# A change to a kernel

A Trainium2 kernel in raw Bass. Each change is traced through the code before it is run; then its result is given, and at the end why.

## The inputs

From the reference program:

~~~python
D_MODEL = 1024
BATCH = 1
SEQ = 256
DEPTH = 1
CHUNK = 64
MEM_LEN = 256
CONV_DIM = D_MODEL
CONV_WIDTH = 3
SB_HEADS = 16
SB_HEAD_DIM = 64
SB_DIM = SB_HEADS * SB_HEAD_DIM
SB_BLOCK = 128
X_HEADS = 4
X_HEAD_DIM = 256
X_DIM = X_HEADS * X_HEAD_DIM
N_BRANCH = 3
D_FF = 4 * D_MODEL
EPS = 1e-6
IN_SPLITS = [CONV_DIM, CONV_DIM, CONV_DIM, SB_DIM, SB_DIM, SB_DIM, X_DIM, N_BRANCH * D_MODEL]
IN_COLS = int(sum(IN_SPLITS))
DEPTH_2 = 2
FOX_HEADS = 8
FOX_HEAD_DIM = 64
FOX_WIDTH = FOX_HEADS * FOX_HEAD_DIM
RET_HEADS = 4
RET_HEAD_DIM = 128
RET_WIDTH = RET_HEADS * RET_HEAD_DIM
MIX_WIDTH = FOX_WIDTH + RET_WIDTH
IN_COLS_2 = 3 * FOX_WIDTH + FOX_HEADS + 4 * RET_WIDTH
D_FF_2 = 4 * D_MODEL
Q_BLOCK = 128
RET_CHUNK = 128
ROPE_BASE = 10000.0
LN_EPS = 1e-5
GN_EPS = 1e-5
DEEPNORM_ALPHA = (2 * DEPTH_2) ** 0.25
DEEPNORM_BETA = (8 * DEPTH_2) ** -0.25
_drawn_inputs = setup_inputs
def setup_inputs(seed=0):
    out = dict(first_inputs(seed))
    for name, value in second_inputs(seed + 1).items():
        if name != "x":
            out[name + "_2"] = value
    return out
def setup_inputs(seed=0):
    import zlib
    import numpy as np
    out = dict(_drawn_inputs(seed))
    spreads = {}
    factors = {'g_mix': 2.689,
     'g_mem': 8.0,
     'q_norm_g': 8.0,
     'k_norm_g': 8.0,
     'g_mlp': 3.034,
     'ret_gn_g_2': 8.0}
    for name, (base, spread) in spreads.items():
        noise = np.random.default_rng([zlib.crc32(name.encode()), seed]).standard_normal(out[name].shape)
        drawn = base * np.exp(spread * noise) if base else spread * noise
        out[name] = __import__('jax').numpy.asarray(drawn.astype(out[name].dtype))
    for name, factor in factors.items():
        out[name] = (out[name] * factor).astype(out[name].dtype)
    return out
~~~

## The kernel

This version passes the check below. Parts that the changes do not touch are left out, as marked.

~~~python
import numpy as np
import concourse.bass as bass
from concourse import mybir
from contextlib import ExitStack
F32 = mybir.dt.float32
F32R = mybir.dt.float32r
ALU = mybir.AluOpType
ACT = mybir.ActivationFunctionType
AX = mybir.AxisListType
P = 128
D = 1024
T = 256
KT = D // P
FF = 4 * D
HALF = KT * 256
LAYERS = 2
EPS_RMS, EPS_LN, EPS_GN = 1e-6, 1e-5, 1e-5
# ... lines 18 to 26 left out
LFV, LF, LFQ, LFK, LRQ, LRK, LRV, LRG, LWO, LFFN = 0, 2, 4, 5, 8, 10, 12, 14, 16, 20
HALVES2 = 52
EVACS1, EVACS2 = 60, 15
FOX_HEADS, RET_HEADS = 8, 4
# ... lines 31 to 37 stand in the diff
class Steps:
    def __init__(self, eng, sem, base=0):
        self.eng, self.sem, self.base, self.n = eng, sem, base, 0
    def mark(self, ins):
        ins.then_inc(self.sem, 1)
        self.n += 1
    def settle(self):
        self.eng.wait_ge(self.sem, self.base + self.n)
def build(nc, mem_t, x_t, x, w1, w2, wf, rows1, rows2, par1, par2, con1, con2, out):
    with ExitStack() as ctx:
        def sb(name, shape, dt=F32):
            return ctx.enter_context(nc.sbuf_tensor(name, shape, dt))
        def sem(name):
            return ctx.enter_context(nc.semaphore(name))
# ... lines 52 to 55 left out
        R_hi, R_lo = sb("R_hi", [P, KT, T], F32R), sb("R_lo", [P, KT, T], F32R)
        Q_hi, Q_lo = sb("Q_hi", [P, KT, T], F32R), sb("Q_lo", [P, KT, T], F32R)
# ... lines 58 to 61 left out
        soft = sb("soft", [P, 2, 384])
        staged = sb("staged", [P, 2, 512])
        sqh = sb("sqh", [P, 2, 512])
        rs = sb("rs", [P, 3, T])
        cst = sb("cst", [P, CONSTS1])
# ... lines 67 to 73 stand in the diff
        past = cst[:, C_PAST:C_PAST + P]
        one_col = cst[:, C_ONE:C_ONE + 1]
        qs, ks = B1, B2
# ... lines 77 to 84 left out
        X = B2[:, :, :].rearrange("p a t -> p (a t)").rearrange("p (m n) -> p m n", m=2)
# ... lines 86 to 93 left out
        fq, fk = B1[:, 0:4, :], B1[:, 4:8, :]
        b3 = B3[:, :, :].rearrange("p a t -> p (a t)")
        fv = b3[:, 0:1024].rearrange("p (m n) -> p m n", m=2)
        rv = b3[:, 1024:2048].rearrange("p (m n) -> p m n", m=2)
        b4 = B4[:, :, :].rearrange("p a t -> p (a t)")
        inner = b4[:, 0:1536].rearrange("p (h n) -> p h n", h=4)
        rott = b4[:, 1536:2048].rearrange("p (h n) -> p h n", h=2)
        rq, rk = B5[:, 0:4, :], B5[:, 4:8, :]
        rg, ro = B6[:, 0:4, :], B6[:, 4:8, :]
        gsq, gr0 = B1[:, 0:4, :], B1[:, 4:8, :]
        gv, ga = B5[:, 0:4, :], B5[:, 4:8, :]
        rsig = sqh[:, :, :].rearrange("p a n -> p (a n)").rearrange("p (h n) -> p h n", h=4)
        con = B7[:, :, :].rearrange("p a t -> p (a t)")
        cos_b = con[:, C_COS:C_COS + T].unsqueeze(1).to_broadcast([P, 2, T])
        sin_b = con[:, C_SIN:C_SIN + T].unsqueeze(1).to_broadcast([P, 2, T])
# ... lines 109 to 116 stand in the diff
        aps = ctx.enter_context(nc.psum_tensor("aps", [P, 4, 512], F32))
        raw_loaded = [sem("raw_loaded0"), sem("raw_loaded1")]
        names = """in_loaded0 in_loaded1 mem_loaded x_loaded par_loaded con_loaded lpar_loaded out_stored
            hi_ready lo_ready gemm_done evac act_step dve_step pads
            nsq nsum nvar nlog nrow nt nhi nlo resid acc_ready sqsum rows_loaded
            t_sq t_var t_log t_z t_tr
            up_tr
            staged_free conv_y cv_hi cv_lo
            sb_z sb_sp sb_soft sb_lb sb_t sb_arg sb_e sb_a sb_o sb_ohi sb_olo
# ... lines 126 to 132 stand in the diff
        def acc(m, cp):
            return aps[:, 2 * m + cp, :]
        def wo_acc(m, cp):
            return gps[:, ((1, 2), (3, 0))[m][cp], :]
# ... lines 137 to 144 left out
        def up_bank(par_, a):
            return gps[:, (2 * par_ + a + 1) % 4, :]
        def evac_count(l):
            return l + 1 if l < 2 else max(l, 3)
        def raw_slot(l):
            return l % 2
# ... lines 151 to 157 stand in the diff
        def _(sp):
            def load(h0, l, src, first=False, n=HALF):
                if not first:
# ... lines 161 to 178 left out
            sp.dma_start(X, x.rearrange("(m p) d -> p m d", p=P)).then_inc(s["x_loaded"], 16)
# ... lines 180 to 186 left out
            sp.dma_start(g_mlp, rows1[0:1, :].to_broadcast([P, D])).then_inc(s["rows_loaded"], 16)
# ... lines 188 to 191 left out
            for ly in range(LAYERS):
# ... lines 193 to 208 left out
                sp.dma_start(lpar[:, :], par2[ly]).then_inc(s["lpar_loaded"], 16)
# ... lines 210 to 226 left out
            for m in range(2):
                for j in range(2):
                    sp.wait_ge(s["t_z"], 4 * (N_LN + 2 * LAYERS - 2) + 2 * m + j + 1)
# ... lines 230 to 233 left out
        def _(act):
            st = Steps(act, s["act_step"])
            def split(h0, l, n=HALF, start=False):
                act.wait_ge(raw_loaded[raw_slot(l)], raw_count(h0, l))
                if not start:
                    act.wait_ge(s["gemm_done"], h0 + (l - 3))
# ... lines 240 to 246 left out
            def two(ap):
                return ap.rearrange("p (a t) -> p a t", a=2)
            def evac(dst, src, done, scale=1.0):
                act.wait_ge(s["gemm_done"], done)
                act.activation(dst, src, ACT.Copy, scale=scale).then_inc(s["evac"], 1)
            def rsqrt_start(v, tmp, r0, done):
                st.mark(act.activation(tmp, v, ACT.Ln))
                st.settle()
                act.activation(r0, tmp, ACT.Exp, scale=-0.5).then_inc(done, 1)
# ... lines 256 to 276 left out
            def mlp_norm():
                for m in range(2):
                    for j in range(2):
                        act.wait_ge(s["resid"], 2 * m + j + 1)
                        act.activation(dump[:, j, :], chunk(X, m, j), ACT.Square, scale=1.0 / 32,
                                       accum_out=stats[:, m, 20 + j:21 + j]).then_inc(s["t_sq"], 1)
# ... lines 283 to 289 left out
            def up(h, l, uu, par_, a, fresh=False):
                act.wait_ge(s["gemm_done"], h + (l + 1))
# ... lines 292 to 299 left out
            def up_relu(h0, l0, ub, m):
                act.wait_ge(s["gemm_done"], h0 + (l0 + m + 1))
# ... lines 302 to 308 left out
            def ffn(h0, l0, n):
# ... lines 310 to 329 left out
                    split(hf, l0 + 13)
                for a in range(2):
                    up(h0, l0 + 26 + a, ub + (14 + a), 1, a)
# ... lines 333 to 338 stand in the diff
                act.activation(Q_hi[:, i, :], gps[:, 3, 0:T], ACT.Copy).then_inc(s["sb_ohi"], 1)
            def sb_softplus(i):
                act.wait_ge(s["sb_z"], i + 1)
# ... lines 342 to 348 left out
                act.activation(b, b, ACT.Ln, bias=one_col).then_inc(s["sb_sp"], 1)
            def sb_exp(i):
                act.wait_ge(s["sb_arg"], i + 1)
                b = spb[:, i % 2, :, :]
                act.activation(b, b, ACT.Exp).then_inc(s["sb_e"], 1)
            def head_squares(n):
                i = n % 4
                act.wait_ge(s["evac"], (MK + n if n < 4 else XQ + n - 4) + 1)
# ... lines 357 to 367 left out
            def cx_copy(h):
# ... lines 369 to 371 left out
                act.activation(xpt, aps[:, 3, :], ACT.Copy).then_inc(s["cx_pt"], 1)
            def cx_exp(h):
# ... lines 374 to 376 left out
                for t in range(2):
                    act.activation(xp[:, t, :], aps[:, h % 2, t * T:(t + 1) * T], ACT.Exp,
                                   bias=small[:, 1, 2 * h + t:2 * h + t + 1], scale=1.0 / 16,
                                   accum_out=small[:, 2, 2 * h + t:2 * h + t + 1]).then_inc(s["cx_exp"], 1)
# ... lines 381 to 389 left out
            for h in range(FFN1):
# ... lines 391 to 416 left out
                elif h < WO1:
                    if (h - 36) % 2 == 0:
                        act.wait_ge(s["gemm_done"], h + 1)
                        act.wait_ge(s["staged_free"], staged_n - 1)
                        act.activation(gate[:, staged_n % 2, :], ps, ACT.Sigmoid).then_inc(s["evac"], 1)
                    else:
# ... lines 423 to 425 left out
                        if h > GATED["conv"]:
                            i = (h - GATED["conv"]) // 2
                            act.wait_ge(s["mg"], i + 1)
                            act.activation(Q_hi[:, 2 * i:2 * i + 2, :], merged[:, 2 * i:2 * i + 2, :],
                                           ACT.Copy).then_inc(s["mg_hi"], 1)
# ... lines 431 to 452 left out
                if XQ <= h < XQ + 4:
                    i = h - XQ
                    act.wait_ge(s["gemm_done"], XQ)
# ... lines 456 to 467 left out
                if h == GATED["x"] - 1:
                    act.wait_ge(s["gemm_done"], h + 1)
# ... lines 470 to 477 left out
            split_gates(HALVES1, 0)
            for ly in range(LAYERS):
# ... lines 480 to 505 stand in the diff
                    done = h0 + (l + 1)
                    a = l % 2
                    if l < LF:
# ... lines 509 to 516 stand in the diff
                    elif l in (LFK, LFK + 2):
                        c = l - LFK
                        evac(fk[:, c:c + 2, :], two(ps), done)
                    elif LRQ <= l < LRK:
                        evac(rq[:, 2 * a:2 * a + 2, :], two(ps), done)
                    elif LRK <= l < LRV:
                        evac(rk[:, 2 * a:2 * a + 2, :], two(ps), done, scale=P ** -0.5)
                    elif l == LRV + 1:
                        for m in range(2):
                            evac(rv[:, m, :], bank(LRV + m), done)
                    elif l == LRG:
                        evac(rg[:, 0:2, :], two(ps), done)
# ... lines 529 to 549 stand in the diff
                        act.activation(rsig, rg, ACT.Sigmoid).then_inc(s["rg_sig"], 1)
                        for b in range(2):
                            act.wait_ge(s["gn_c"], ly * 2 + (b + 1))
                            act.activation(gsq[:, 2 * b:2 * b + 2, :], ro[:, 2 * b:2 * b + 2, :],
# ... lines 554 to 559 left out
                        for b in range(2):
                            act.wait_ge(s["gn_y"], ly * 2 + (b + 1))
                            act.activation(Q_hi[:, 4 + 2 * b:6 + 2 * b, :], ro[:, 2 * b:2 * b + 2, :],
                                           ACT.Copy).then_inc(s["gn_hi"], 1)
# ... lines 564 to 571 left out
        def _(dve):
            st = Steps(dve, s["dve_step"])
# ... lines 574 to 578 left out
            def two(ap):
                return ap.rearrange("p (a t) -> p a t", a=2)
            def rsqrt(ps, scale, eps, v, r0, a, r, ready, log, count, done, between=None):
                dve.tensor_scalar(v, ps, scale, eps, ALU.mult, ALU.add).then_inc(ready, 1)
# ... lines 583 to 648 left out
            def sum_done(n, m, j, last):
                if m == 0:
                    dve.wait_ge(s["acc_ready"], 2 * n + j + 1)
                else:
                    dve.wait_ge(s["gemm_done"], last - 1 + j)
# ... lines 654 to 829 left out
            for h in range(FFN1):
# ... lines 831 to 840 left out
                if CH <= h < MK:
                    dve.wait_ge(s["evac"], h + 1)
# ... lines 843 to 845 left out
                    if h < CB:
                        t = u[:, 2 * i:2 * i + 2, 2:T + 2]
                        dve.wait_ge(s["pads"], 1)
                        dve.tensor_tensor(t, t, sg, ALU.mult).then_inc(s["staged_free"], 1)
# ... lines 850 to 860 left out
                    else:
                        t = y[:, 2 * i:2 * i + 2, :]
                        dve.tensor_tensor(t, t, sg, ALU.mult).then_inc(s["staged_free"], 1)
                elif 36 <= h < WO1 and (h - 36) % 2 == 1:
                    i = (h - 36) // 2 % 4
                    dve.wait_ge(s["evac"], h + 1)
# ... lines 867 to 869 left out
                    if h < GATED["x"]:
                        dve.tensor_tensor(m, two(sg), two(gg), ALU.mult).then_inc(s["staged_free"], 1)
                    else:
                        st.mark(dve.tensor_tensor(sg, sg, gg, ALU.mult))
                        st.settle()
                        dve.tensor_tensor(m, m, two(sg), ALU.add).then_inc(s["staged_free"], 1)
# ... lines 876 to 919 left out
            for a in range(2):
                split(HALVES1, LF + a, n=32)
            dve.wait_ge(s["con_loaded"], 16)
            for ly in range(LAYERS):
# ... lines 924 to 1007 stand in the diff
                        split(h0, LWO + 3)
                        dve.wait_ge(s["rg_sig"], ly + 1)
                        for h in range(RET_HEADS):
                            ins = dve.scalar_tensor_tensor(rg[:, h, :], rg[:, h, :],
                                                           lpar[:, GN_G + h:GN_G + h + 1], rsig[:, h, :],
# ... lines 1013 to 1018 left out
                        def pair(buf, b):
                            return buf[:, 2 * b:2 * b + 2, :]
                        def gn_root(b):
                            dve.wait_ge(s["gn_v"], ly * 2 + (b + 1))
                            dve.wait_ge(s["gn_log"], ly * 2 + (b + 1))
                            newton(pair(gv, b), pair(gr0, b), pair(ga, b), pair(gv, b), None)
                        def gn_lo(b):
                            dve.wait_ge(s["gn_hi"], ly * 2 + (b + 1))
                            dve.tensor_tensor(Q_lo[:, 4 + 2 * b:6 + 2 * b, :], pair(ro, b),
                                              Q_hi[:, 4 + 2 * b:6 + 2 * b, :].bitcast(F32),
# ... lines 1029 to 1035 stand in the diff
                                dve.tensor_tensor(pair(ro, 0), pair(gv, 0), pair(rg, 0), ALU.mult)\
                                   .then_inc(s["gn_y"], 1)
                                dve.wait_ge(s["gn_y"], ly * 2 + 1)
# ... lines 1039 to 1054 left out
        def _(pe):
            def rows_part(l, bank_, op_hi, op_lo, nts, ks, split_count=None):
# ... lines 1057 to 1061 left out
                for k in ks:
                    if k % 2:
                        continue
                    pair = [(k + j, nt) for nt in nts for j in range(2)]
# ... lines 1066 to 1075 left out
            def rows_first(h0, l, bank_, op_hi, op_lo, split_count=None):
# ... lines 1077 to 1082 left out
                ins.then_inc(s["gemm_done"], 1)
# ... lines 1084 to 1101 left out
            def tokens_half(h0, l, g, banks, op_hi, op_lo, second_free=None):
                pe.wait_ge(s["lo_ready"], h0 + (l + 1))
                tokens_part(l, gps[:, banks[0], :], 0, g, op_hi, op_lo, start=(g == 0), stop=(g == 1))
                if second_free is not None:
                    pe.wait_ge(s["evac"], second_free)
                tokens_part(l, gps[:, banks[1], :], 1, g, op_hi, op_lo, start=(g == 0), stop=(g == 1))\
                    .then_inc(s["gemm_done"], 1)
# ... lines 1109 to 1115 left out
            def tokens_after_norm(h0, l, n, banks, op_hi, op_lo, src, ready, count):
                for m in range(2):
                    turn(n, m, src, ready, count)
                    for g in range(2):
# ... lines 1120 to 1123 left out
                        if m == 1:
                            ins.then_inc(s["gemm_done"], 1)
# ... lines 1126 to 1130 left out
            def ffn(h0, l0, n, src, ready, count):
# ... lines 1132 to 1136 left out
                def down(h, l, par_, uu, first=False):
                    pe.wait_ge(s["hidden"], uu)
                    for a in range(2):
# ... lines 1140 to 1142 left out
                        ins.then_inc(s["gemm_done"], 1)
# ... lines 1144 to 1239 left out
            sum_tiles(B5, (0, 1), aps[:, 3, 0:T], True, True).then_inc(s["nsum"], 1)
            for h in range(FFN1):
                if 3 <= h < WO1:
                    pe.wait_ge(s["evac"], h - 2)
# ... lines 1244 to 1268 left out
                elif h < WO1 + 2:
# ... lines 1270 to 1273 left out
                    ins.then_inc(s["gemm_done"], 1)
                elif h == WO1 + 2:
                    for m in range(2):
                        for a in range(2):
# ... lines 1278 to 1280 left out
                            ins.then_inc(s["acc_ready" if m == 0 else "gemm_done"], 1)
                if h == MEM0 + 2:
                    pe.wait_ge(s["nrow"], 1)
                    pe.wait_ge(s["sqsum"], 2)
                    sum_tiles(B5, (0, 1), aps[:, 3, 0:T], True, True).then_inc(s["nsum"], 1)
                if SB0 <= h <= SB0 + 18 and h % 2 == 0:
                    t = (h - SB0) // 2
                    if t == 2:
                        pe.wait_ge(s["evac"], CC)
                    if t >= 2:
                        sb_values(t - 2)
                    if t < SB_PAIRS:
                        if t == 0:
                            pe.wait_ge(s["evac"], SV)
# ... lines 1295 to 1307 left out
            pe.wait_ge(s["evac"], EVACS1)
            ffn(0, FFN1, 0, scaled, s["t_z"], 0)
            pe.wait_ge(s["con_loaded"], 16)
            for ly in range(LAYERS):
# ... lines 1312 to 1374 stand in the diff
                        pe.wait_ge(s["lo_ready"], h0 + (l + 1))
                    def free(l):
                        pe.wait_ge(s["evac"], e0 + evac_count(l))
                    half_ready(LWO)
                    free(LRV + 1)
                    tokens_part(LWO, wo_acc(0, 0), 0, 0, Q_hi, Q_lo, start=True, ks=range(3),
# ... lines 1381 to 1387 stand in the diff
                    retention_variance(0)
                    half_ready(LWO + 1)
                    free(LRG)
                    tokens_part(LWO + 1, wo_acc(0, 1), 0, 0, Q_hi, Q_lo, start=True)
                    retention_variance(1)
                    free(LRG + 1)
                    tokens_part(LWO + 1, wo_acc(1, 1), 1, 0, Q_hi, Q_lo, start=True)\
                        .then_inc(s["gemm_done"], 1)
                    for b, ks in enumerate((range(0, 2), range(2, 4))):
                        for a in range(2):
                            half_ready(LWO + 2 + a)
                            ins = tokens_part(LWO + 2 + a, wo_acc(0, a), 0, 1, Q_hi, Q_lo, stop=(b == 1), ks=ks,
                                              hi_ready=(s["gn_hi"], ly * 2 + b + 1),
                                              lo_ready=(s["gn_lo"], ly * 2 + b + 1))
                            if b == 1:
                                ins.then_inc(s["acc_ready"], 1)
                    for a in range(2):
                        tokens_part(LWO + 2 + a, wo_acc(1, a), 1, 1, Q_hi, Q_lo, stop=True)\
                            .then_inc(s["gemm_done"], 1)
                pe.wait_ge(s["ffn_relu"], ly * 16 + 16)
                for l in range(LWO):
                    if l == LFQ:
                        pe.wait_ge(s["evac"], e0 + 2)
                    elif l > LFQ and l != LRV + 1:
                        pe.wait_ge(s["evac"], e0 + evac_count(l - 3))
# ... lines 1413 to 1420 left out
                    elif LF <= l < LFQ:
# ... lines 1422 to 1430 left out
                        ins.then_inc(s["gemm_done"], 1)
                    elif LFQ <= l < LRV or LRG <= l:
                        rows_first(h0, l, b, H_hi, H_lo)
                    elif l == LRV:
# ... lines 1435 to 1471 stand in the diff
    i = np.arange(P)
    c1 = np.zeros((P, CONSTS1), np.float32)
    c1[:, C_ID:C_ID + P] = np.eye(P)
    c1[:, C_GT:C_GT + P] = i[:, None] > i[None, :]
# ... lines 1476 to 1496 left out
def kernel(**inputs):
# ... lines 1498 to 1526 left out
    for ly in range(LAYERS):
        w = a["w_in_2"][ly]
        fq, fk = halves(w[:, 0:512]), halves(w[:, 512:1024])
# ... lines 1530 to 1534 left out
    w2 = np.concatenate(w2)
    def cols(v):
        return v.reshape(-1, P).T
    par1 = np.concatenate([cols(a[n]) for n in ("g_mix", "g_mem", "q_norm_g", "k_norm_g")]
# ... lines 1539 to 1545 stand in the diff
    arrays = {"mem_t": a["mem"][0].T, "x_t": a["x"][0].T, "x": a["x"][0], "w1": w1, "w2": w2,
              "wf": np.stack(wf), "rows1": a["g_mlp"][0:1], "rows2": rows2, "par1": par1, "par2": par2, "con1": con1, "con2": con2}
    arrays = {k: np.ascontiguousarray(v) for k, v in arrays.items()}
# ... lines 1549 to 1555 left out
~~~

## The check

Each version is built for the chip and then run in the instruction-level simulator with its race detector on. The run must end, and the outputs must be finite and agree with the reference within bounds. A version can fail by a data race, a semaphore race, a deadlock, NaN or inf, wrong values, a read of memory that it has not written, or a refusal by the build. The simulator fills memory that was never written with NaN and refuses most reads of bytes that still belong to an earlier tile. The race detector takes semaphore waits and drains, with what follows from them, as order. Queue order serves between TensorE's matmuls and transposes, except in the row-tile case below; on another engine it does not order a compute instruction's write after an earlier compute instruction's read, whatever the distance. It also counts as data races, when nothing orders them, two engines on one PSUM bank and 32-partition quadrant, reads included; two matmuls from different row tiles of one tiling mode into one bank and quadrant; and two Pool instructions in which different Q7 cores both read or both write the same 16 partitions, the cores being counted from each operand's start partition. A wait on an engine's compute instruction covers its earlier compute instructions. Most reads of SBUF or PSUM bytes last written under another tensor's name are refused, padding included.

## Change 1, to the kernel above

~~~diff
--- before.py
+++ after.py
@@ -31,7 +31,7 @@
 SB_PAIRS, X_HEADS = 8, 4
 G_MIX, G_MEM, G_Q, G_K, CONVW = 0, 8, 16, 18, 20
 PARAMS1 = 44
-GN_G, B_F, PARAMS2 = 0, 4, 12
+GN_G, B_F, PARAMS2 = 0, 4, 5
 N_MLP, N_END, N_LN = 0, 1, 2
 C_ID, C_GT, C_LE, C_ONE, C_PAST, CONSTS1 = 0, 128, 256, 384, 512, 640
 C_COS, C_SIN, C_DECAY, C_ROT, C_CAUSAL, CONSTS2 = 0, 256, 512, 1536, 1664, 2048
@@ -67,7 +67,6 @@
         par = sb("par", [P, PARAMS1])
         lpar = sb("lpar", [P, PARAMS2])
         small = sb("small", [P, 4, 16])
-        fgate = sb("fgate", [P, 2, 16])
         ident, gt = cst[:, C_ID:C_ID + P], cst[:, C_GT:C_GT + P]
         le_one = cst[:, C_LE:C_LE + 2 * P]
         le, ones = cst[:, C_LE:C_LE + P], cst[:, C_ONE:C_ONE + P]
@@ -109,8 +108,12 @@
         decay = con[:, C_DECAY:C_DECAY + 4 * T].rearrange("p (h n) -> p h n", h=4)
         rot = con[:, C_ROT:C_ROT + P]
         causal = con[:, C_CAUSAL:C_CAUSAL + 384]
-        fm = soft
         gate_rows = soft[0:FOX_HEADS, 0, 0:T]
+        gate_tmp = soft[0:FOX_HEADS, 1, 0:T]
+        decays = rs[:, :, :].rearrange("p a t -> p (a t)")[0:FOX_HEADS, 256:640]
+        picks = R_lo[0:FOX_HEADS, 0:4, :].rearrange("p a t -> p (a t)").rearrange("p (h q) -> p h q", h=FOX_HEADS)
+        decays_hi = R_hi[0:FOX_HEADS, 0:2, :].rearrange("p a t -> p (a t)")[:, 0:384]
+        decays_lo = R_hi[0:FOX_HEADS, 2:4, :].rearrange("p a t -> p (a t)")[:, 0:384]
         fl = spb[:, 0, :, :]
         fpt = spb[:, 1, :, :]
         gps = ctx.enter_context(nc.psum_tensor("gps", [P, 4, 512], F32))
@@ -126,7 +129,7 @@
             hsq hn_sum hn_var hn_log hn_row hn_norm
             cx_s cx_max cx_exp cx_p cx_t cx_pt cx_o cx_oe ox_hi ox_lo
             mg mg_hi mg_lo ffn_relu ffn_sq ffn_hi hidden
-            f_cols f_gate f_logit f_sp f_m fx_s fx_l fx_max fx_e fx_p fx_t fx_pt fx_o fx_ohi fx_oe
+            f_pick f_sp f_decay f_dhi f_dlo fx_s fx_l fx_max fx_e fx_p fx_t fx_pt fx_o fx_ohi fx_oe
             rt_mm rt_x rg_sig rn_s rn_m rn_o rn_oe gn_mean gn_c gn_sq gn_var gn_v gn_log gn_y gn_hi gn_lo""".split()
         s = {n: sem(n) for n in names}
         block = ctx.enter_context(nc.Block())
@@ -151,7 +154,15 @@
         def ring(l):
             return l % 4
         def retention_bank(h):
-            return (gps[:, 3, :], aps[:, 0, :], aps[:, 1, :], gps[:, 3, :])[h]
+            return (aps[:, 1, :], gps[:, 3, :], aps[:, 0, :], aps[:, 2, :])[h]
+        def retention_out(b):
+            return (aps[:, 1, :], aps[:, 0, :])[b]
+        def retention_sums(b):
+            return (aps[:, 3, :], aps[:, 2, :])[b]
+        def rotated(r):
+            return (aps[:, 0, :], aps[:, 0, :], aps[:, 1, :], aps[:, 0, :])[r]
+        def blocks(cols):
+            return [cols[:, t:t + 3:2].unsqueeze(2) for t in range(2)]
         def raw_count(h0, l):
             return h0 * 8 + (l // 2 + 1) * 16
         @block.sync
@@ -333,6 +344,9 @@
                     split(h0, l0 + 30 + a)
                 if n < LAYERS:
                     split(h0, l0 + 32)
+                    act.wait_ge(s["gemm_done"], h0 + (l0 + 28))
+                    act.activation(picks, ident[0:FOX_HEADS, 0:FOX_HEADS].unsqueeze(2)
+                                   .to_broadcast([FOX_HEADS, FOX_HEADS, P]), ACT.Copy).then_inc(s["f_pick"], 1)
                     split(h0, l0 + 33)
             def sb_out(i):
                 act.wait_ge(s["sb_o"], i + 1)
@@ -480,26 +494,26 @@
                 h0 = ly * HALVES2 + HALVES1
                 e0 = ly * EVACS2 + EVACS1
                 def fox_softplus():
-                    act.wait_ge(s["f_logit"], ly + 1)
-                    fa = small[:, 0, :]
-                    st.mark(act.activation(fa, fgate[:, 0, :], ACT.Abs))
+                    act.wait_ge(s["evac"], e0 + evac_count(LF + 1))
+                    st.mark(act.activation(gate_tmp, gate_rows, ACT.Abs))
                     st.settle()
-                    st.mark(act.activation(fa, fa, ACT.Exp, scale=-1.0))
+                    st.mark(act.activation(gate_tmp, gate_tmp, ACT.Exp, scale=-1.0))
                     st.settle()
-                    act.activation(fa, fa, ACT.Ln, bias=one_col).then_inc(s["f_sp"], 1)
+                    act.activation(gate_tmp, gate_tmp, ACT.Ln, bias=one_col[0:FOX_HEADS, :]).then_inc(s["f_sp"], 1)
                 def fox_out(c):
-                    act.wait_ge(s["fx_o"], ly * 8 + (2 * c + 2))
-                    act.activation(Q_hi[:, c, :], aps[:, 3, 0:T], ACT.Copy).then_inc(s["fx_ohi"], 1)
-                def fox_copy(h):
-                    act.wait_ge(s["fx_t"], ly * 8 + (h + 1))
-                    act.activation(fpt[:, h % 2, :], aps[:, 2, 0:384], ACT.Copy).then_inc(s["fx_pt"], 1)
-                def fox_exp(h):
-                    act.wait_ge(s["fx_max"], ly * 8 + (h + 1))
-                    for t, (c0, c1) in enumerate(((0, 128), (128, 384))):
-                        act.activation(fl[:, h % 2, c0:c1], fl[:, h % 2, c0:c1], ACT.Exp,
-                                       bias=small[:, 1, 2 * h + t:2 * h + t + 1],
-                                       accum_out=small[:, 2, 2 * h + t:2 * h + t + 1])\
-                           .then_inc(s["fx_e"], 1)
+                    act.wait_ge(s["fx_o"], ly * 4 + c + 1)
+                    act.activation(Q_hi[:, c, :], gps[:, 3, 0:T], ACT.Copy).then_inc(s["fx_ohi"], 1)
+                def fox_copy(c):
+                    act.wait_ge(s["fx_t"], ly * 4 + c + 1)
+                    act.activation(fpt, aps[:, 2:4, 0:384], ACT.Copy).then_inc(s["fx_pt"], 1)
+                def fox_exp(c):
+                    act.wait_ge(s["fx_max"], ly * 4 + c + 1)
+                    for hh in range(2):
+                        for t, (c0, c1) in enumerate(((0, 128), (128, 384))):
+                            i = 4 * c + 2 * hh + t
+                            act.activation(fl[:, hh, c0:c1], fl[:, hh, c0:c1], ACT.Exp,
+                                           bias=small[:, 1, i:i + 1], accum_out=small[:, 2, i:i + 1])\
+                               .then_inc(s["fx_e"], 1)
                 act.preload_act_table_set("natural_log_exp_and_others")
                 for l in range(LWO):
                     ps = bank(l)
@@ -509,8 +523,10 @@
                         evac(fv[:, l, :], ps, done)
                     elif l == LF + 1:
                         act.wait_ge(s["gemm_done"], done)
-                        act.activation(gate_rows, gps[0:FOX_HEADS, LF % 3, 0:T], ACT.Copy)\
-                           .then_inc(s["evac"], 1)
+                        act.wait_ge(s["lpar_loaded"], 16 * (ly + 1))
+                        act.activation(gate_rows, gps[0:FOX_HEADS, LF % 3, 0:T], ACT.Identity,
+                                       bias=lpar[0:FOX_HEADS, B_F:B_F + 1]).then_inc(s["evac"], 1)
+                        fox_softplus()
                     elif l in (LFQ, LFQ + 2):
                         c = l - LFQ
                         evac(fq[:, c:c + 2, :], two(ps), done, scale=0.125)
@@ -529,21 +545,20 @@
                     elif l == LRG + 1:
                         evac(rg[:, 2:4, :], two(ps), done)
                     if l == LFQ:
-                        act.wait_ge(s["f_cols"], ly + 1)
-                        act.activation(fgate[:, 0, :], gps[:, 3, 0:16], ACT.Copy).then_inc(s["f_gate"], 1)
-                        fox_softplus()
+                        act.wait_ge(s["f_decay"], ly + 1)
+                        act.activation(decays_hi, decays, ACT.Copy).then_inc(s["f_dhi"], 1)
+                    if 8 <= l <= 14 and l % 2 == 0:
+                        fox_out((l - 8) // 2)
+                    if 7 <= l <= 13 and l % 2 == 1:
+                        fox_copy((l - 7) // 2)
+                    if 6 <= l <= 12 and l % 2 == 0:
+                        fox_exp((l - 6) // 2)
                     if l <= LRG:
                         split(h0, l + 4)
-                    if l >= 9 and l <= 15 and l % 2 == 1:
-                        fox_out((l - 9) // 2)
-                    if 7 <= l < 15:
-                        fox_copy(l - 7)
-                    if 6 <= l < 14:
-                        fox_exp(l - 6)
                     if l == LRG + 1:
                         for b in range(2):
                             act.wait_ge(s["rn_o"], ly * 2 + (b + 1))
-                            act.activation(ro[:, 2 * b:2 * b + 2, :], two(aps[:, b, :]), ACT.Copy)\
+                            act.activation(ro[:, 2 * b:2 * b + 2, :], two(retention_out(b)), ACT.Copy)\
                                .then_inc(s["rn_oe"], 1)
                         split(h0, LWO + 3)
                         act.wait_ge(s["evac"], e0 + evac_count(l))
@@ -924,84 +939,80 @@
                 h0 = ly * HALVES2 + HALVES1
                 e0 = ly * EVACS2 + EVACS1
                 f0 = ly * 8
-                logf = fgate[:, 1, :]
-                def forget(h):
-                    if h >= 1:
-                        dve.wait_ge(s["fx_s"], f0 + h)
-                    m = fm[:, h % 2, :]
-                    dve.tensor_scalar(m[:, 0:256], le_one, logf[:, h:h + 1], None, ALU.mult)
-                    dve.tensor_scalar(m[:, 256:384], le, logf[:, 8 + h:9 + h], None, ALU.mult)\
-                       .then_inc(s["f_m"], 1)
-                def fox_max(h):
-                    dve.wait_ge(s["fx_s"], f0 + (h + 1))
-                    if h >= 2:
-                        dve.wait_ge(s["fx_t"], f0 + (h - 1))
-                    lg = fl[:, h % 2, :]
-                    dve.tensor_tensor(lg, aps[:, h % 2, 0:384], causal, ALU.add).then_inc(s["fx_l"], 1)
-                    dve.wait_ge(s["fx_l"], f0 + (h + 1))
-                    dve.tensor_reduce(small[:, 3, 2 * h:2 * h + 1], lg[:, 0:128], AX.X, ALU.max)
-                    st.mark(dve.tensor_reduce(small[:, 3, 2 * h + 1:2 * h + 2], lg[:, 128:384],
-                                              AX.X, ALU.max))
+                def fox_decays():
+                    dve.wait_ge(s["f_sp"], ly + 1)
+                    st.mark(dve.scalar_tensor_tensor(gate_tmp, gate_rows, 0.0, gate_tmp, ALU.min, ALU.subtract))
                     st.settle()
-                    dve.tensor_scalar(small[:, 1, 2 * h:2 * h + 2], small[:, 3, 2 * h:2 * h + 2],
-                                      -1.0, None, ALU.mult).then_inc(s["fx_max"], 1)
-                def fox_scale(h):
-                    dve.wait_ge(s["fx_e"], ly * 16 + (2 * h + 2))
-                    lg = fl[:, h % 2, :]
-                    st.mark(dve.reciprocal(small[:, 3, 2 * h:2 * h + 2], small[:, 2, 2 * h:2 * h + 2]))
+                    st.mark(dve.tensor_tensor_scan(decays[:, 128:384], one_col[0:FOX_HEADS, :].to_broadcast([FOX_HEADS, T]),
+                                                   gate_tmp, 0.0, ALU.mult, ALU.subtract))
                     st.settle()
-                    dve.tensor_scalar(lg[:, 0:128], lg[:, 0:128], small[:, 3, 2 * h:2 * h + 1],
-                                      None, ALU.mult)
-                    dve.tensor_scalar(lg[:, 128:384], lg[:, 128:384], small[:, 3, 2 * h + 1:2 * h + 2],
-                                      None, ALU.mult).then_inc(s["fx_p"], 1)
+                    dve.tensor_copy(decays[:, 0:128], decays[:, 128:256]).then_inc(s["f_decay"], 1)
+                def fox_decays_lo():
+                    dve.wait_ge(s["f_dhi"], ly + 1)
+                    dve.wait_ge(s["f_decay"], ly + 1)
+                    dve.tensor_tensor(decays_lo, decays, decays_hi.bitcast(F32), ALU.subtract)\
+                       .then_inc(s["f_dlo"], 1)
+                def fox_max(c):
+                    dve.wait_ge(s["fx_s"], ly * 4 + c + 1)
+                    if c >= 1:
+                        dve.wait_ge(s["fx_t"], ly * 4 + c)
+                    dve.tensor_tensor(fl, aps[:, 0:2, 0:384], causal.unsqueeze(1).to_broadcast([P, 2, 384]), ALU.add)\
+                       .then_inc(s["fx_l"], 1)
+                    dve.wait_ge(s["fx_l"], ly * 4 + c + 1)
+                    top = small[:, 3, 4 * c:4 * c + 4]
+                    dve.tensor_reduce(top[:, 0:3:2], fl[:, :, 0:128], AX.X, ALU.max)
+                    st.mark(dve.tensor_reduce(top[:, 1:4:2], fl[:, :, 128:384], AX.X, ALU.max))
+                    st.settle()
+                    dve.tensor_scalar(small[:, 1, 4 * c:4 * c + 4], top, -1.0, None, ALU.mult)\
+                       .then_inc(s["fx_max"], 1)
+                def fox_scale(c):
+                    dve.wait_ge(s["fx_e"], ly * 16 + 4 * c + 4)
+                    r = small[:, 3, 4 * c:4 * c + 4]
+                    st.mark(dve.reciprocal(r, small[:, 2, 4 * c:4 * c + 4]))
+                    st.settle()
+                    first, second = blocks(r)
+                    dve.tensor_tensor(fl[:, :, 0:128], fl[:, :, 0:128], first.to_broadcast([P, 2, P]), ALU.mult)
+                    dve.tensor_tensor(fl[:, :, 128:384], fl[:, :, 128:384], second.to_broadcast([P, 2, T]),
+                                      ALU.mult).then_inc(s["fx_p"], 1)
                 def fox_out(c):
                     dve.wait_ge(s["fx_ohi"], ly * 4 + (c + 1))
-                    dve.tensor_tensor(Q_lo[:, c, :], aps[:, 3, 0:T], Q_hi[:, c, :].bitcast(F32),
+                    dve.tensor_tensor(Q_lo[:, c, :], gps[:, 3, 0:T], Q_hi[:, c, :].bitcast(F32),
                                       ALU.subtract).then_inc(s["fx_oe"], 1)
                 def rotate(r):
                     x = (rq if r < 2 else rk)[:, 2 * (r % 2):2 * (r % 2) + 2, :]
                     dve.wait_ge(s["rt_mm"], ly * 4 + (r + 1))
-                    st.mark(dve.tensor_tensor(rott, two(gps[:, 3, :]), sin_b, ALU.mult))
+                    st.mark(dve.tensor_tensor(rott, two(rotated(r)), sin_b, ALU.mult))
                     st.mark(dve.tensor_tensor(x, x, cos_b, ALU.mult))
                     st.settle()
                     dve.tensor_tensor(x, x, rott, ALU.add).then_inc(s["rt_x"], 1)
                 for l in range(LWO):
+                    def retention_mask(h):
+                        sc = retention_bank(h)
+                        dve.wait_ge(s["rn_s"], ly * 4 + (h + 1))
+                        dve.tensor_tensor(inner[:, h, 0:256], sc[:, 0:256], decay[:, h, :], ALU.mult)
+                        dve.tensor_tensor(inner[:, h, 256:384], sc[:, 256:384], decay[:, h, 0:128],
+                                          ALU.mult).then_inc(s["rn_m"], 1)
+                    if l == LF + 1:
+                        fox_decays()
                     if l == LFQ:
-                        dve.wait_ge(s["f_gate"], ly + 1)
-                        dve.wait_ge(s["lpar_loaded"], ly * 16 + 16)
-                        fg = fgate[:, 0, :].rearrange("p (a h) -> p a h", a=2)
-                        dve.tensor_tensor(fg, fg, lpar[:, B_F:B_F + 8].unsqueeze(1).to_broadcast([P, 2, 8]),
-                                          ALU.add).then_inc(s["f_logit"], 1)
-                        dve.wait_ge(s["f_logit"], ly + 1)
-                        dve.wait_ge(s["f_sp"], ly + 1)
-                        st.mark(dve.scalar_tensor_tensor(logf, fgate[:, 0, :], 0.0, small[:, 0, :],
-                                                         ALU.min, ALU.subtract))
-                        st.settle()
-                    if l >= 9 and l <= 15 and l % 2 == 1:
-                        fox_out((l - 9) // 2)
-                    if l == 5:
-                        forget(0)
-                    if 6 <= l < 14:
-                        fox_max(l - 6)
-                        if l < 13:
-                            forget(l - 5)
-                        fox_scale(l - 6)
-                    if 9 <= l < 13:
-                        rotate(l - 9)
-                    if l in (LRG - 1, LRG):
-                        for h in ((0,) if l < LRG else (1, 2, 3)):
-                            sc = retention_bank(h)
-                            dve.wait_ge(s["rn_s"], ly * 4 + (h + 1))
-                            dve.tensor_tensor(inner[:, h, 0:256], sc[:, 0:256], decay[:, h, :], ALU.mult)
-                            dve.tensor_tensor(inner[:, h, 256:384], sc[:, 256:384], decay[:, h, 0:128],
-                                              ALU.mult).then_inc(s["rn_m"], 1)
+                        fox_decays_lo()
+                    if 6 <= l <= 12 and l % 2 == 0:
+                        fox_max((l - 6) // 2)
+                    if 8 <= l <= 14 and l % 2 == 0:
+                        fox_out((l - 8) // 2)
+                    if 6 <= l <= 12 and l % 2 == 0:
+                        fox_scale((l - 6) // 2)
+                    for r in {9: (0,), 11: (1, 2), 13: (3,)}.get(l, ()):
+                        rotate(r)
+                    for h in {13: (0, 1), 14: (2, 3)}.get(l, ()):
+                        retention_mask(h)
                     if l <= LRG:
                         split(h0, l + 4)
                     if l == LRG + 1:
                         def centre(b):
                             t = ro[:, 2 * b:2 * b + 2, :]
                             dve.wait_ge(s["gn_mean"], ly * 2 + (b + 1))
-                            dve.scalar_tensor_tensor(t, two(aps[:, 2 + b, :]), -1.0 / P, t, ALU.mult,
+                            dve.scalar_tensor_tensor(t, two(retention_sums(b)), -1.0 / P, t, ALU.mult,
                                                      ALU.add).then_inc(s["gn_c"], 1)
                         centre(0)
                         centre(1)
@@ -1029,7 +1040,7 @@
                                               ALU.subtract).then_inc(s["gn_lo"], 1)
                         for b in range(2):
                             dve.wait_ge(s["gn_var"], ly * 2 + (b + 1))
-                            dve.tensor_scalar(pair(gv, b), two(aps[:, b, :]), 1.0 / P, EPS_GN,
+                            dve.tensor_scalar(pair(gv, b), two(retention_out(b)), 1.0 / P, EPS_GN,
                                               ALU.mult, ALU.add).then_inc(s["gn_v"], 1)
                             if b == 1:
                                 gn_root(0)
@@ -1312,63 +1323,70 @@
                 h0 = ly * HALVES2 + HALVES1
                 e0 = ly * EVACS2 + EVACS1
                 f0 = ly * 8
-                def fox_scores(h):
-                    pe.wait_ge(s["f_m"], f0 + (h + 1))
-                    if h >= 2:
-                        pe.wait_ge(s["fx_l"], f0 + (h - 1))
-                    q = fq[64 * (h % 2):64 * (h % 2) + 64, h // 2, :]
-                    k = fk[64 * (h % 2):64 * (h % 2) + 64, h // 2, :]
-                    m = fm[:, h % 2, :]
-                    o = aps[:, h % 2, :]
-                    pe.matmul(o[:, 0:128], q[:, 0:128], k[:, 0:128], start=True, stop=False)
-                    pe.matmul(o[:, 0:128], m[:, 0:128], gt, start=False, stop=True)
-                    pe.matmul(o[:, 128:384], q[:, 128:256], k, start=True, stop=False)
-                    pe.matmul(o[:, 128:256], m[:, 128:256], gt, start=False, stop=False)
-                    pe.matmul(o[:, 128:256], m[:, 256:384], ones, start=False, stop=False)
-                    pe.matmul(o[:, 256:384], m[:, 256:384], gt, start=False, stop=True)\
-                      .then_inc(s["fx_s"], 1)
-                def fox_transpose(h):
-                    pe.wait_ge(s["fx_p"], f0 + (h + 1))
-                    if h >= 1:
-                        pe.wait_ge(s["fx_pt"], f0 + h)
-                    for c in range(3):
-                        ins = pe.transpose(aps[:, 2, c * P:(c + 1) * P],
-                                           fl[:, h % 2, c * P:(c + 1) * P], ident)
+                def fox_scores(c):
+                    if c >= 1:
+                        pe.wait_ge(s["fx_l"], ly * 4 + c)
+                    for hh in range(2):
+                        q, k = (b[64 * hh:64 * hh + 64, c, :] for b in (fq, fk))
+                        pe.matmul(aps[:, hh, 0:128], q[:, 0:128], k[:, 0:128], start=True, stop=False,
+                                  skip_group_check=True)
+                        pe.matmul(aps[:, hh, 128:384], q[:, 128:256], k, start=False, stop=False,
+                                  skip_group_check=True)
+                    if c == 0:
+                        pe.wait_ge(s["f_pick"], ly + 1)
+                        pe.wait_ge(s["f_dlo"], ly + 1)
+                    for hh in range(2):
+                        pick = picks[:, 2 * c + hh, :]
+                        pe.matmul(aps[:, hh, 0:384], pick, decays_hi, start=False, stop=False,
+                                  skip_group_check=True)
+                        ins = pe.matmul(aps[:, hh, 0:384], pick, decays_lo, start=False, stop=True,
+                                        skip_group_check=True)
+                    ins.then_inc(s["fx_s"], 1)
+                def fox_transpose(c):
+                    pe.wait_ge(s["fx_p"], ly * 4 + c + 1)
+                    if c >= 1:
+                        pe.wait_ge(s["fx_pt"], ly * 4 + c)
+                    for hh in range(2):
+                        for j in range(3):
+                            ins = pe.transpose(aps[:, 2 + hh, j * P:(j + 1) * P],
+                                               fl[:, hh, j * P:(j + 1) * P], ident)
                     ins.then_inc(s["fx_t"], 1)
-                def fox_values(h):
-                    pe.wait_ge(s["fx_pt"], f0 + (h + 1))
-                    if h % 2 == 0 and h >= 2:
-                        pe.wait_ge(s["fx_oe"], ly * 4 + h // 2)
-                    o = aps[64 * (h % 2):64 * (h % 2) + 64, 3, :]
-                    pt = fpt[:, h % 2, :]
-                    pe.matmul(o[:, 0:256], fv[:, 0, 64 * h:64 * h + 64], pt[:, 0:256],
-                              start=True, stop=False)
-                    pe.matmul(o[:, 128:256], fv[:, 1, 64 * h:64 * h + 64], pt[:, 256:384],
-                              start=False, stop=True).then_inc(s["fx_o"], 1)
+                def fox_values(c):
+                    pe.wait_ge(s["fx_pt"], ly * 4 + c + 1)
+                    if c >= 1:
+                        pe.wait_ge(s["fx_oe"], ly * 4 + c)
+                    for hh in range(2):
+                        d = 64 * (2 * c + hh)
+                        o = gps[64 * hh:64 * hh + 64, 3, :]
+                        pt = fpt[:, hh, :]
+                        pe.matmul(o[:, 0:256], fv[:, 0, d:d + 64], pt[:, 0:256], start=True, stop=False)
+                        ins = pe.matmul(o[:, 128:256], fv[:, 1, d:d + 64], pt[:, 256:384],
+                                        start=False, stop=True)
+                    ins.then_inc(s["fx_o"], 1)
                 def rotate(r):
                     x = (rq if r < 2 else rk)[:, 2 * (r % 2):2 * (r % 2) + 2, :]
                     if r >= 1:
                         pe.wait_ge(s["rt_x"], ly * 4 + r)
                     pe.wait_ge(s["evac"], e0 + (LRQ + r))
-                    pe.matmul(gps[:, 3, :], rot, x, start=True, stop=True).then_inc(s["rt_mm"], 1)
+                    pe.matmul(rotated(r), rot, x, start=True, stop=True).then_inc(s["rt_mm"], 1)
                 def retention_values(b):
                     pe.wait_ge(s["rn_m"], ly * 4 + 2 * b + 2)
                     for h in (2 * b, 2 * b + 1):
-                        o = aps[:, b, (h % 2) * T:(h % 2 + 1) * T]
+                        o = retention_out(b)[:, (h % 2) * T:(h % 2 + 1) * T]
                         pe.matmul(o, rv[:, 0, h * P:(h + 1) * P], inner[:, h, 0:256],
                                   start=True, stop=False)
                         ins = pe.matmul(o[:, 128:256], rv[:, 1, h * P:(h + 1) * P],
                                         inner[:, h, 256:384], start=False, stop=True)
                     ins.then_inc(s["rn_o"], 1)
                 def retention_mean(b):
-                    pe.wait_ge(s["rn_m"], ly * 4 + 4)
-                    pe.wait_ge(s["fx_oe"], ly * 4 + 4)
+                    if b == 1:
+                        pe.wait_ge(s["rn_m"], ly * 4 + 4)
                     pe.wait_ge(s["rn_oe"], ly * 2 + (b + 1))
-                    pe.matmul(aps[:, 2 + b, :], ones, ro[:, 2 * b:2 * b + 2, :],
+                    pe.matmul(retention_sums(b), ones, ro[:, 2 * b:2 * b + 2, :],
                               start=True, stop=True).then_inc(s["gn_mean"], 1)
                 def retention_variance(b):
                     pe.wait_ge(s["gn_sq"], ly * 2 + (b + 1))
-                    pe.matmul(aps[:, b, :], ones, gsq[:, 2 * b:2 * b + 2, :],
+                    pe.matmul(retention_out(b), ones, gsq[:, 2 * b:2 * b + 2, :],
                               start=True, stop=True).then_inc(s["gn_var"], 1)
                 def w_out():
                     def half_ready(l):
@@ -1381,7 +1399,6 @@
                                 hi_ready=(s["fx_oe"], ly * 4 + 3))
                     tokens_part(LWO, wo_acc(0, 0), 0, 0, Q_hi, Q_lo, ks=range(3, 4),
                                 hi_ready=(s["fx_oe"], ly * 4 + 4))
-                    retention_mean(0)
                     retention_mean(1)
                     tokens_part(LWO, wo_acc(1, 0), 1, 0, Q_hi, Q_lo, start=True)\
                         .then_inc(s["gemm_done"], 1)
@@ -1435,37 +1452,45 @@
                         tokens_half(h0, l, 0, (b, (b + 1) % 3), H_hi, H_lo, e0 + evac_count(l - 2))
                     elif l == LRV + 1:
                         tokens_half(h0, l, 1, ((l - 1) % 3, b), H_hi, H_lo)
-                    if l == LFQ:
-                        pe.wait_ge(s["evac"], e0 + 3)
-                        for m in range(2):
-                            ins = pe.matmul(gps[:, 3, m * 8:m * 8 + 8], gate_rows[:, m * P:(m + 1) * P],
-                                            ident[0:FOX_HEADS, 0:FOX_HEADS], start=True, stop=True)
-                        ins.then_inc(s["f_cols"], 1)
-                    if 8 <= l < 16:
-                        fox_values(l - 8)
-                    if 7 <= l < 15:
-                        fox_transpose(l - 7)
-                    if 6 <= l < 14:
+                    def retention_scores(h):
+                        sc = retention_bank(h)
+                        pe.matmul(sc[:, 0:256], rk[:, h, 0:128], rq[:, h, :], start=True, stop=True)
+                        pe.matmul(sc[:, 256:384], rk[:, h, 128:256], rq[:, h, 128:256],
+                                  start=True, stop=True).then_inc(s["rn_s"], 1)
+                    if l == 14:
+                        pe.wait_ge(s["rt_x"], ly * 4 + 4)
+                        retention_scores(2)
+                        pe.wait_ge(s["fx_pt"], ly * 4 + 4)
+                        retention_scores(3)
+                        pe.wait_ge(s["rn_m"], ly * 4 + 2)
+                    if 8 <= l <= 14 and l % 2 == 0:
+                        fox_values((l - 8) // 2)
+                    if 6 <= l <= 12 and l % 2 == 0:
                         if l == 6:
                             pe.wait_ge(s["evac"], e0 + LFK)
-                        fox_scores(l - 6)
-                    if 9 <= l < 13:
-                        rotate(l - 9)
-                    if l in (LRG - 1, LRG):
-                        pe.wait_ge(s["rt_x"], ly * 4 + 4)
-                        for h in ((0,) if l < LRG else (1, 2, 3)):
-                            if h == 1:
-                                pe.wait_ge(s["fx_l"], f0 + 8)
-                            if h == 3:
-                                pe.wait_ge(s["rn_m"], ly * 4 + 1)
-                            sc = retention_bank(h)
-                            pe.matmul(sc[:, 0:256], rk[:, h, 0:128], rq[:, h, :], start=True, stop=True)
-                            pe.matmul(sc[:, 256:384], rk[:, h, 128:256], rq[:, h, 128:256],
-                                      start=True, stop=True).then_inc(s["rn_s"], 1)
-                    if l == LRG + 1:
+                        fox_scores((l - 6) // 2)
+                    if 7 <= l <= 13 and l % 2 == 1:
+                        fox_transpose((l - 7) // 2)
+                    if l == 9:
+                        pe.wait_ge(s["fx_l"], ly * 4 + 2)
+                        rotate(0)
+                    if l == 11:
+                        pe.wait_ge(s["fx_l"], ly * 4 + 3)
+                        rotate(1)
+                        rotate(2)
+                    if l == 13:
+                        pe.wait_ge(s["fx_l"], ly * 4 + 4)
+                        rotate(3)
+                        retention_scores(0)
+                        pe.wait_ge(s["fx_oe"], ly * 4 + 3)
+                        retention_scores(1)
+                    if l == 14:
                         pe.wait_ge(s["evac"], e0 + evac_count(LRV + 1))
                         retention_values(0)
+                    if l == 15:
                         retention_values(1)
+                        retention_mean(0)
+                w_out()
                 w_out()
                 ffn(h0, LFFN, ly + 1, X, s["t_z"], 4 * (1 + 2 * ly))
 def shape_constants():
@@ -1539,7 +1564,7 @@
                           + [cols(a["conv_w"][0, j]) for j in range(3)], axis=1)
     par2 = np.stack([np.concatenate(
         [cols(a["ret_gn_g_2"][ly])]
-        + [np.broadcast_to(a["b_forget_2"][ly], (P, FOX_HEADS))], axis=1) for ly in range(LAYERS)])
+        + [np.pad(a["b_forget_2"][ly], (0, P - FOX_HEADS))[:, None]], axis=1) for ly in range(LAYERS)])
     rows2 = np.stack([np.concatenate([a[f"ln{i}_{n}_2"][ly] for n in "gb"])
                       for ly in range(LAYERS) for i in (1, 2)])
     con1, con2 = shape_constants()
~~~

### Trace

1. Hunks in order.
- PARAMS2 goes 12→5. `fgate` and `fm` go.
- New views: `gate_tmp` (soft), `decays` (rs), `picks` (R_lo), `decays_hi/lo` (R_hi).
- Semaphores f_cols, f_gate, f_logit, f_m go; f_pick, f_decay, f_dhi, f_dlo come.
- `retention_bank` becomes aps1, gps3, aps0, aps2. New `retention_out` (aps1, aps0), `retention_sums` (aps3, aps2), `rotated`, `blocks`.
- ACT: `picks` is written in `ffn`. The gate evacuation gains a bias. Softplus runs on 8 rows. fox copy, exp and out go per head pair.
- DVE: a scan makes the decays. max, scale, out, rotate and mask are regrouped.
- PE: scores, transposes, values and rotations are paired and moved. `retention_mean(0)` leaves `w_out` for l=15. A line `+                w_out()` stands above the context line `w_out()`.
- par2: one forget column, padded to 128 partitions.

2. Parameters. GN_G takes columns 0..3 and B_F column 4, so width 5 fits. par2 is `cols` (4 columns) plus one column, 5. The bias `lpar[0:FOX_HEADS, B_F:B_F + 1]` follows `act.wait_ge(s["lpar_loaded"], 16 * (ly + 1))`. That closes the load.

3. Decay chain. ACT at l=3 evacuates gate_rows, then Abs, Exp and Ln with settles, then f_sp. DVE waits f_sp, forms min(x,0) minus softplus, settles, scans into decays[128:384], settles, and copies columns 0:128 with f_decay. rs flattened is 768 wide, so 256:640 lies inside. The state runs as state*1 − logf, giving −F_k; the F_q part is constant along a row and drops out of softmax. ACT at l=4 waits f_decay; DVE waits f_dhi and f_decay. PE waits f_pick and f_dlo before its first read. The values hold.

4. Scores, c=0. The first matmul has start=True on columns 0:128, which clears the bits of the whole bank in the written quadrants. Columns 128:384 then meet clear bits and overwrite, so start=False is sound there. The decay matmuls add afterwards. Do row tiles clash? hh=0 and hh=1 use aps0 and aps1, different banks, and the pick operands have 8 rows from partition 0, a smaller tile than the 64-row one. That suspicion ends without a fault.

5. Pair pipeline. PE l=6 makes fx_s 1; DVE l=6 makes fx_l, fx_max and, after fx_e 4, fx_p 1. PE l=7 transposes into aps2/3; ACT l=7 copies, fx_pt 1. PE l=8 runs values into gps3, then scores(1) after fx_l 1. DVE l=8 waits fx_s 2 and fx_t 1 before rewriting fl, then runs fox_out(0). At the last trip, l=12 makes fx_s 4 and fx_p 4, l=13 fx_t 4 and fx_pt 4, l=14 waits fx_oe 3 and runs values(3). No wait points forward in a cycle.

6. Rotations and masks. rotate(0) writes aps0 after fx_l 2, while scores(2) at l=10 comes after it on PE. Does scores(2) overwrite aps0 before DVE reads the rotation? DVE at l=9 runs rotate(0) before fox_max(2), but PE scores(2) waits only for fx_l 2 by name. Before it at l=10, PE runs fox_values(1), which waits `fx_oe` 1, a DVE increment at l=8, earlier than rotate(0). The other waits for half l=10 concern lo_ready: `rows_first` is largely left out, but DVE split(l+4) for l=9 feeds l=13 only. `evac` does not cover DVE's `rotate(0)`. So printed lines show no direct order here; omitted lines around the half may hold one.

7. Correction to step 6: fox_transpose is at odd l. fox_values(1) at l=10 waits fx_pt 2, an ACT copy of transposes made at PE l=9, before rotate(0). Nothing there covers rt_x 1. The order stays unshown, a possible data race on aps0. rotate(1) at l=11 does wait rt_x 1, but after scores(2).

8. Retention, l=13/14. rotate(3) waits rt_x 3 and fx_l 4. scores(0) goes to aps1 after rotate(2) was read (rt_x 3), scores(1) to gps3 after fx_oe 3. l=14: scores(2) to aps0 after rt_x 4, scores(3) to aps2 after fx_pt 4. `rn_m` 2 comes before values(3) into gps3 and retention_values(0) into aps1. DVE produces rn_m 2 at l=13. At l=15 values(1) waits rn_m 4, and mean(0) waits rn_oe 1 and writes aps3, whose fox reader is covered by fx_pt 4. That part closes.

9. The call count of `w_out`. After the loop over l, the new file has `w_out()` twice, then `ffn(...)`. The hunk header gives 37→45 lines; counting 11 context and 34 added lines gives 45, so the doubled line is real. Nothing in `w_out` holds state: every wait is a `wait_ge` with the same value, already met.

10. Second trip, ly=0. half_ready(LWO) is met, free(LRV+1) is met, fx_oe 3 and 4 are met. PE at once issues `tokens_part(LWO, wo_acc(0, 0), ..., start=True)` into gps bank 1. DVE reads that bank for the residual after `dve.wait_ge(s["acc_ready"], 2 * n + j + 1)`, a count the first trip produced. Does PE wait for that read? The waits reached first are on lo_ready, evac and fx_oe, all from before the residual. Nothing orders the DVE read before the new matmul. TensorE writing a bank and quadrant while VectorE reads it is the collision the Trainium skill's PSUM page names.

11. The weights too. Ring slot is l % 4. The ACT split of half 20 waits `gemm_done` ≥ h0+17, met in the first trip, and writes slot 0. The second trip reads half LWO=16, slot 0 again, with no wait for its order against that write. It is a second data race, with other weights read.

12. Counters. The second trip adds 4 to gemm_done, 2 to acc_ready, 1 to gn_mean and 2 to gn_var, and `ffn` and layer 1 thresholds do not count them. Later waits pass early, so consumers touch banks before their matmuls. All come from PE in order, so this is not different engines meeting one wait. Counts run ahead, so nothing starves on them.

13. Weighing. The doubled `w_out` is certain on every schedule: unordered writes to gps banks that DVE reads, and ring slots rewritten under PE's reads. The aps0 question of step 6 would be the same kind. Wrong values would follow, but the race detector should meet the unordered accesses first. The forecast is a data race.

Verdict before the run: it fails with a data race (chance of passing: 3 in 100).

### Result

The version failed with a data race.

~~~text
PsumBankConflict: PSUM bank conflict (core 0): PE WRITE(aps) and the earlier DVE READ(aps) both use PSUM bank 4, partitions 0-31, and nothing orders them: the earlier instruction is DVE instruction #422 and engine PE is only synchronized with DVE instructions through #420.
Prior Instruction I-2542 : DVE TensorTensor wait:S[rt_mm]>=1 out=[dt.float32@B4_set+1536:[[2064, 128], [1, 512]]] in=[dt.float32@aps_set:[[2048, 128], [1, 512]], dt.float32@B7_set+256:[[2048, 128], [0, 2], [1, 256]]] op=AluOpType.mult  update:S[dve_step]++1
Current Instruction I-7618 :  PE Matmult wait:S[fx_l]>=2 out=[dt.float32@aps_set:[[2048, 128], [1, 128]]] in=[dt.float32@B1_set+1536:[[2048, 64], [1, 128]], dt.float32@B1_set+512:[[2048, 64], [1, 128]]] start_tensor_calc=True stop_tensor_calc=False tile_size=(64, 128) tile_position=(0, 0) 
~~~

## Trying a fix

Step 7 found it: I-2542 (`rt_mm` 1) is DVE #422, `rotate(0)` reading aps0, bank 4. I-7618 is `fox_scores(2)`, waiting only `fx_l` 2; PE knows DVE through #420. `fox_scores(3)` likewise omits `rt_x` 3. Steps 9-11's doubled `w_out()` also goes.

~~~diff
--- before.py
+++ after.py
@@ -1327,4 +1327,6 @@
                     if c >= 1:
                         pe.wait_ge(s["fx_l"], ly * 4 + c)
+                    if c >= 2:
+                        pe.wait_ge(s["rt_x"], ly * 4 + 2 * c - 3)
                     for hh in range(2):
                         q, k = (b[64 * hh:64 * hh + 64, c, :] for b in (fq, fk))
@@ -1492,5 +1494,4 @@
                         retention_mean(0)
                 w_out()
-                w_out()
                 ffn(h0, LFFN, ly + 1, X, s["t_z"], 4 * (1 + 2 * ly))
 def shape_constants():
~~~

The added counts are `rt_x` 1 for pair 2 and 3 for pair 3, made by DVE at l=9 and l=11 from rotations that PE has already issued, so no wait is circular. They cover the DVE reads of aps0 and aps1. One `w_out()` restores every later count. The remaining risk is a fault past I-7618, in the moved retention banks or the reused `R_hi`, `R_lo` and `rs` space, whose other users are partly left out. Chance of passing: 88 in 100.

The patched version passed the check.

The patched version passed in the simulator, though it was not run on a chip. The pass bears out both edits together, but tests neither the `rt_x` 3 wait nor the single `w_out()` alone. The patch cures the missing order and keeps the pairing and the moved banks. It gives up the overlap of `fox_scores(2)` and `fox_scores(3)` with the rotations' DVE work. Rotating in a bank that the scores do not use could serve only if one were free.

## Why change 1 failed

The rule comes from the check: two engines on one PSUM bank and quadrant need an order. In the old kernel the rotations went to `gps[:, 3, :]`, apart from the fox score banks, so `fx_l` was enough for the scores.

The doubled `w_out()` is a separate fault that the failing run did not reach; by the same rule its second trip would need a wait on the DVE reads of its banks.

A chip would be at risk too: the Trainium skill's PSUM page gives `PSUM_COLLISION` and wrong read data when a TensorE write and a VectorE read overlap there.

The trace in hindsight. The forecast was right, but the cause that it put first was not the reported one: it rested on the doubled `w_out()`. Steps 6 and 7 found the reported pair and left it as possible because of omitted lines; the message settles that no such line orders it.

Step 13 weighs the two faults badly: it puts "The doubled `w_out` is certain on every schedule" ahead of "The aps0 question", but the stop came at l=10 of layer 0, before any `w_out`. The run does not refute what the step says of `w_out`.

The trace missed `fox_scores(3)` against the DVE read of `rotated(2)` in aps bank 1. The races of steps 10 and 11 are likely, not run; the patched version has one `w_out()`, so neither arises there.

To carry over. When a change moves a matmul output into a PSUM bank that another pipeline stage reuses, check that the bank's next writer is ordered after the new reader, by a wait on that reader's semaphore or through other waits, and not only after the old one.
